# A change to a kernel

A Trainium2 kernel in raw Bass. Each change is traced through the code before it is run; then its result is given, and at the end why.

## The inputs

From the reference program:

~~~python
D_MODEL = 1024
BATCH = 1
SEQ = 512
DEPTH = 2
GRID_W = 64
D_MIX = D_MODEL
ATTN_WIDTH = D_MIX // 2
SSD_WIDTH = D_MIX - ATTN_WIDTH
HEAD_DIM = 64
N_Q_HEADS = ATTN_WIDTH // HEAD_DIM
N_KV_HEADS = 2
KV_WIDTH = N_KV_HEADS * HEAD_DIM
Q_BLOCK = 128
ROPE_THETA = 10000.0
ROPE_AXIS_DIM = HEAD_DIM // 2
SSD_HEAD_DIM = 64
SSD_HEADS = SSD_WIDTH // SSD_HEAD_DIM
SSD_GROUPS = 2
D_STATE = 128
D_CONV = 5
CONV_PAD = D_CONV // 2
CHUNK = 128
CONV_CH = SSD_WIDTH + 2 * SSD_GROUPS * D_STATE
DT_MIN = 0.001
DT_MAX = 0.1
D_IN_PROJ = ATTN_WIDTH + 2 * KV_WIDTH + SSD_WIDTH + CONV_CH + 2 * SSD_HEADS
D_FF = -(-8 * D_MODEL // (3 * 256)) * 256
EPS = 1e-6
CTX_LEN = 256
RMS_EPS = 1e-6
N_MOD = 6
SHORT_W = 3
HY_WIDTH = 512
HY_EMB = 33
HY_FF = 64
HY_FAST = 0.3
HY_SLOW = 1.5
HY_TARGET = 1e-2
HY_SHIFT = 0.05
ML_HEADS = 4
ML_HEAD_DIM = 128
ML_WIDTH = ML_HEADS * ML_HEAD_DIM
ML_CHUNK = 64
IN0_COLS = 3 * HY_WIDTH + 4 * ML_WIDTH + 4 * ML_HEADS
MLA_HEADS = 8
MLA_NOPE = 128
def setup_inputs(seed=0):
    out = dict(first_inputs(seed))
    for name, value in second_inputs(seed + 1).items():
        if name != "x":
            out[name + "_2"] = value
    return out
def setup_inputs(seed=0):
    import zlib
    import numpy as np
    out = dict(_drawn_inputs(seed))
    spreads = {}
    factors = {'q_norm_w': 8.0,
     'k_norm_w': 8.0,
     'conv_b': 3.528,
     'ssd_norm_w': 3.073,
     'norm_ffn_w': 3.036,
     'final_norm_w': 2.734,
     'ctx_2': 2.999,
     'ada_b_0_2': 2.719,
     'norm_mix_0_2': 8.0,
     'norm_ffn_0_2': 31.701,
     'hy_conv_b_2': 8.0,
     'hy_fb1_2': 8.0,
     'hy_fb2_2': 8.0,
     'hy_freq_2': 8.0,
     'ml_norm_g_2': 200.0,
     'ffn_conv_b_0_2': 49.492,
     'ada_b_1_2': 3.098,
     'norm_mix_1_2': 38.583,
     'norm_ffn_1_2': 48.178,
     'mla_q_norm_2': 47.778,
     'mla_kv_norm_2': 59.402,
     'ffn_conv_b_1_2': 64.0,
     'final_norm_2': 24.664,
     'ml_conv_w_2': 8.0,
     'ml_gate_b_2': 3.432}
    for name, (base, spread) in spreads.items():
        noise = np.random.default_rng([zlib.crc32(name.encode()), seed]).standard_normal(out[name].shape)
        drawn = base * np.exp(spread * noise) if base else spread * noise
        out[name] = jnp.asarray(drawn.astype(out[name].dtype))
    for name, factor in factors.items():
        out[name] = (out[name] * factor).astype(out[name].dtype)
    return out
~~~

## The kernel

This version passes the check below. Parts that the changes do not touch are left out, as marked.

~~~python
from contextlib import ExitStack, contextmanager
from itertools import count
import numpy as np
import concourse.bass as bass
from concourse import mybir
F32 = mybir.dt.float32
F32R = mybir.dt.float32r
ALU = mybir.AluOpType
ACT = mybir.ActivationFunctionType
AX = mybir.AxisListType
P = 128
D = 1024
KT = D // P
CTX, SEQ = 256, 512
TOK = CTX + SEQ
LAT = slice(CTX, TOK)
LT = SEQ // P
# ... lines 18 to 45 left out
class Ring:
    def __init__(self, nc, ctx, tiles):
# ... lines 48 to 51 left out
        self.arrived = [ctx.enter_context(nc.semaphore("weights_arrived_even", num=100)),
                        ctx.enter_context(nc.semaphore("weights_arrived_odd", num=101))]
# ... lines 54 to 76 left out
    def products(self, pe, n, outs, pairs, before=None):
        kt, s = self.cols(n) // P, n % 2
        pe.wait_ge(self.split, n + 1)
        for k in range(kt):
            if before:
                before(k)
            m = slice(k * P, (k + 1) * P)
# ... lines 84 to 89 left out
class Modulation:
    def __init__(self, nc, ctx, weights, out, place):
        self.w, self.out, self.tiles = weights, out, weights.shape[0]
# ... lines 93 to 95 left out
        self.arrived = [ctx.enter_context(nc.semaphore("ada_even", num=105)),
                        ctx.enter_context(nc.semaphore("ada_odd", num=106))]
# ... lines 98 to 142 left out
class Rms:
# ... lines 144 to 159 left out
    def bring_back(self, pe):
        t = 0
        for n, (_, w) in enumerate(self.segs):
            for m in range(w // P):
                mm = pe.matmul(self.spread[:, n, m * P:(m + 1) * P], self.cols[:, t:t + 1].broadcast_to([P, P]),
# ... lines 165 to 169 left out
def norm_split(nc, K, src, pair, k0, segs, tiles, size, gain, h, shift=None, keep=None, sums=None):
    hi, lo = pair
    a0, total = segs[0][0], sum(w for _, w in segs)
    span = slice(a0, a0 + total)
# ... lines 174 to 275 left out
class Line:
    def __init__(self, nc, K, R, place, M=None, mix=()):
# ... lines 278 to 282 left out
        self.banks = None
# ... lines 284 to 299 left out
    def slot(self, t, a, w):
        return self.banks[:, 2 * (t % 3):2 * (t % 3) + 2].rearrange("p b c -> p (b c)")[:, a:a + w]
# ... lines 302 to 307 left out
    def run(self, *stages):
        nc = self.nc
        with ExitStack() as ctx:
            self.banks = ctx.enter_context(nc.psum_tensor(unique("banks"), [P, 8, 512], F32))
            self.spread_ps = self.banks[:, 6:8]
# ... lines 313 to 342 left out
class Norm:
    def __init__(self, Z, segs, after):
        self.Z, self.segs, self.after = Z, segs, after
# ... lines 346 to 349 left out
        self.span = slice(a0, a0 + self.n * P)
        self.before = 0
    def use(self, tiles):
        self.before = tiles
    def sums(self, pe):
        Z, S = self.Z, self.Z.K["squares"][:, self.span]
# ... lines 356 to 363 left out
        Z = self.Z
# ... lines 365 to 368 left out
        Z = self.Z
# ... lines 370 to 372 left out
    def bring_back(self, pe):
        Z = self.Z
        pe.wait_ge(Z.rstd_ready, self.rstd0 + 1)
        t = 0
        for n, (_, w) in enumerate(self.segs):
            for m in range(w // P):
                mm = pe.matmul(Z.spread_ps[:, n, m * P:(m + 1) * P],
                               Z.K["rstd_cols"][:, t:t + 1].broadcast_to([P, P]), Z.K["ident"], start=True, stop=True)
# ... lines 381 to 383 left out
        Z = self.Z
# ... lines 385 to 411 left out
        self.Z, self.x, self.span, self.H, self.arrived = Z, x, span, H, arrived
# ... lines 413 to 417 left out
        Z, H, S = self.Z, self.H, self.Z.K["squares"]
# ... lines 419 to 430 left out
        Z, H, S = self.Z, self.H, self.Z.K["squares"][:, self.span]
# ... lines 432 to 444 left out
class Residual(Stage):
    def __init__(self, Z, tiles, rhs, x, segs, gate=None, scaled=False, H=None, squares=False, after=None, kept=None,
                 ada=False, twice=None, shifts=None):
        self.shifts = shifts
        self.Z, self.n, self.rhs, self.x, self.segs, self.gate = Z, tiles, rhs, x, segs, gate
        self.scaled, self.H, self.squares, self.after, self.kept, self.ada = scaled, H, squares, after, kept, ada
# ... lines 451 to 454 left out
        self.span = slice(a0, a0 + sum(w for _, w in segs))
# ... lines 456 to 477 left out
        Z = self.Z
# ... lines 479 to 485 left out
        Z = self.Z
# ... lines 487 to 496 left out
        Z, H = self.Z, self.H
# ... lines 498 to 512 left out
        Z, H = self.Z, self.H
# ... lines 514 to 556 left out
class Up(Stage):
    def __init__(self, Z, f0, H, hid, norm=None, h_base=None, conv=None, ada=False):
        self.Z, self.f0, self.H, self.hid, self.norm, self.h_base, self.conv, self.ada = Z, f0, H, hid, norm, h_base, conv, ada
# ... lines 560 to 568 left out
        if conv:
# ... lines 570 to 581 left out
        Z = self.Z
# ... lines 583 to 595 left out
    def scalar(self, act):
        Z = self.Z
        if self.norm:
            self.norm.root(act)
        if self.conv:
            act.wait_ge(Z.pads_zero, self.pads0 + 1)
        for i in range(HALF):
# ... lines 603 to 607 left out
            if self.conv:
# ... lines 609 to 625 left out
    def vector(self, dve):
        Z, K = self.Z, self.Z.K
# ... lines 628 to 657 left out
        def convolved(i):
            n, t, f = self.first + 2 * i, self.t0 + 2 * i, self.f0 + i
            taps = self.conv[0].rearrange("p (n w) -> p n w", w=3)
            bias = self.conv[1].rearrange("p (n w) -> p n w", w=1)
# ... lines 662 to 706 left out
        if self.conv:
# ... lines 708 to 716 left out
        for i in range(HALF):
            convolved(i) if self.conv else plain(i)
        low(HALF - 1)
class Shifted(Stage):
    def __init__(self, Z, kinds, H, norm, h_base, taps=None, bias=None, held=0, twice=None, keep=None):
        self.Z, self.kinds, self.H, self.norm, self.h_base, self.taps, self.bias = Z, kinds, H, norm, h_base, taps, bias
# ... lines 723 to 725 left out
        self.convs = [j for j, (_, _, conv, _) in enumerate(kinds) if conv is not None]
# ... lines 727 to 738 left out
        Z, H = self.Z, self.H
# ... lines 740 to 754 left out
    def scalar(self, act):
        Z, H = self.Z, self.H
        def finish(j):
            func, home, conv, _ = self.kinds[j]
            if conv is not None:
# ... lines 760 to 766 left out
        for j, (func, home, conv, bias) in enumerate(self.kinds):
# ... lines 768 to 777 left out
            for p, (at, w) in enumerate(H.padded):
                v, a = H.v[p], H.tokens[p][0]
                if conv is not None:
# ... lines 781 to 785 left out
            last.then_inc(Z.gate_raw if conv is not None else Z.drained, 1)
# ... lines 787 to 790 left out
    def vector(self, dve):
        Z, K, H = self.Z, self.Z.K, self.H
# ... lines 793 to 798 left out
        for j, (_, _, conv, _) in enumerate(self.kinds):
# ... lines 800 to 816 left out
            if conv is None:
# ... lines 818 to 821 left out
            dve.tensor_scalar(o, raw[:, lo:lo + span], self.taps[:, conv, 1:2], self.bias[:, conv, 0:1],
                              ALU.mult, ALU.add).then_inc(Z.conv_step, 1)
            dve.wait_ge(Z.conv_step, self.step0 + 2 * m + 1)
            dve.scalar_tensor_tensor(o, raw[:, lo - 1:lo - 1 + span], self.taps[:, conv, 0:1], o,
                                     ALU.mult, ALU.add).then_inc(Z.conv_step, 1)
            dve.wait_ge(Z.conv_step, self.step0 + 2 * m + 2)
            dve.scalar_tensor_tensor(o, raw[:, lo + 1:lo + 1 + span], self.taps[:, conv, 2:3], o,
                                     ALU.mult, ALU.add).then_inc(Z.conv_ready, 1)
class Shifts(Stage):
    def __init__(self, Z, H, shift):
        self.Z, self.H, self.shift = Z, H, shift
        self.hi0 = Z.take("turned_on", 2)
        self.at = slice(H.form.total, H.form.total + 2)
# ... lines 835 to 847 left out
class Twice:
    WIDTH = TOK + SEQ
    def __init__(self, Z, x, weight):
        self.Z, self.x, self.weight = Z, x, weight
# ... lines 852 to 855 left out
        self.after = after
# ... lines 857 to 859 left out
        self.before = tiles
# ... lines 861 to 865 left out
        Z = self.Z
# ... lines 867 to 873 left out
        Z = self.Z
# ... lines 875 to 881 left out
        Z = self.Z
# ... lines 883 to 892 left out
    def spread(self, pe, out, col, n):
        for m in range(n):
            mm = pe.matmul(out[:, m * P:(m + 1) * P], self.cols(col + m, col + m + 1).broadcast_to([P, P]),
# ... lines 896 to 898 left out
        Z = self.Z
# ... lines 900 to 903 left out
        Z = self.Z
# ... lines 905 to 923 left out
        self.Z, self.x, self.kept, self.ready = Z, x, kept, ready
# ... lines 925 to 929 left out
        self.Z = Z
# ... lines 931 to 934 left out
        self.Z, self.x, self.norm, self.weight, self.out = Z, x, norm, weight, out
# ... lines 936 to 956 left out
    def __init__(self, Z, tiles, rhs, form, high, low, rest=None, paired=None, also=None):
        self.also = also
        self.Z, self.n, self.rhs, self.form = Z, tiles, rhs, form
# ... lines 960 to 968 left out
        Z = self.Z
# ... lines 970 to 973 left out
        Z = self.Z
# ... lines 975 to 983 left out
        Z = self.Z
# ... lines 985 to 1001 left out
        self.Z, self.w, self.high, self.low, self.source = Z, w, high, low, source
    def sync(self, sp):
        sp.dma_start(self.w[:], self.source).then_inc(self.Z.mix["values_in"], 16)
class Values(Stage):
    ROWS = [slice(0, 64), slice(64, P)]
    COUNTS = ["values_in", "values_hi", "values_split", "values_ready", "rope_swapped", "rope_step", "rope_turned",
              "rope_hi", "rope_lo"]
    def __init__(self, Z, weights, latents, out, queries, keys, stacked, keys_hi, keys_lo, turned, queries_at):
        self.Z, self.weights, self.latents, self.out = Z, weights, latents, out
# ... lines 1011 to 1014 left out
    def product(self, t):
        n = 2 * ((self.t0 + t) % 3)
        return self.Z.banks[:, n:n + 2]
    def tensor(self, pe):
        Z, on, H = self.Z, self.Z.mix, self.latents
        W = self.weights
# ... lines 1021 to 1037 left out
    def scalar(self, act):
        on, W = self.Z.mix, self.weights
# ... lines 1040 to 1055 left out
        Z, on = self.Z, self.Z.mix
# ... lines 1057 to 1077 left out
def attention(nc, K, heads, keys, scale, score_parts, values, vrows, out):
# ... lines 1079 to 1081 left out
    with ExitStack() as ctx:
        pr = ctx.enter_context(nc.sbuf_tensor(unique("probs"), [P, 2, keys], F32))
        pt = ctx.enter_context(nc.sbuf_tensor(unique("probs_t"), [P, 2, kt, SEQ], F32))
        sm = ctx.enter_context(nc.sbuf_tensor(unique("rows"), [P, 2, 4], F32))
# ... lines 1086 to 1089 left out
        with stage(nc, "scores_ready", "max_ready", "exp_done", "probs_ready", "turned", "turned_copied",
# ... lines 1091 to 1159 left out
            def _(act):
# ... lines 1161 to 1174 left out
                for n in range(NQ):
# ... lines 1176 to 1180 left out
                    act.activation(dst, src, ACT.Exp, bias=sm[:, n % 2, 1:2], scale=scale,
# ... lines 1182 to 1210 left out
                dve.tensor_copy(dst, src)
def weave(*strands):
    due = [(next(s, None), n, s) for n, s in enumerate(strands)]
    while True:
        due = [d for d in due if d[0] is not None]
        if not due:
            return
        at, n, s = min(due, key=lambda d: d[:2])
        due[due.index((at, n, s))] = (next(s, None), n, s)
IN_TILES = ["k", "q0", "q1", "q2", "q3", "v", "dt", "x0", "x1", "x2", "x3", "b0", "b1", "c0", "c1", "z0", "z1", "z2", "z3"]
FIRST_CONV, FIRST_Z = IN_TILES.index("x0"), IN_TILES.index("z0")
STEPS = 32
STATES = [(0, 0), (1, 3), (0, 1), (1, 2), (0, 2), (1, 1)]
BANK_SCORES, BANK_TURNED, BANK_OUT, BANK_BACK, BANK_AUX = 2, 4, 5, 6, 7
class FirstMix(Stage):
    COUNTS = {"k_squared": 5, "head_sums": 5, "k_root": 1, "k_inverted": 1, "k_spread": 1, "k_normed": 1, "q_root": 1,
              "q_inverted": 1, "swapped": 5, "roped": 5, "rope_step": 15, "v_turned": 1, "v_copied": 1,
              "scores": STEPS, "max": STEPS, "max_step": STEPS, "exp": STEPS, "turned": STEPS, "turned_copied": STEPS,
              "mixed": STEPS, "sum_inverted": STEPS, "token_rows": STEPS, "out_turned": 16, "out_hi": 16, "out_lo": 16,
              "pads": 1, "first_tap": 8, "tap": 24, "conv_done": 8, "conv_silu": 2, "z_silu": 1, "dt_abs": 1, "dt_turned": 1,
              "dt_log": 3, "dt_step": 3, "dt_ready": 1, "rows_hi": 1, "rows_lo": 1, "aux_ready": 16, "aux_free": 16,
              "state_weights": 6, "state_scaled": 4, "decays": 8, "decayed": 8, "masked": 8, "diag": 8,
              "diag_exp": 8, "weights": 8, "scaled_c": 8, "y": 8, "skipped": 8, "gated": 4, "mix_squares": 4,
              "mix_sums": 1, "roots": 1, "inverses": 1, "spreads": 2, "finished": 4, "fine_hi": 4, "fine_lo": 4}
    def __init__(self, Z, c, layer, H, norm, h_base):
        self.Z, self.c, self.layer, self.H, self.norm, self.h_base = Z, c, layer, H, norm, h_base
        self.first, self.t0 = Z.take_tiles(len(IN_TILES))
        self.pace = 1.2
        self.on = Z.mix
        norm.use(self.t0)
        at = [0]
        def buf(name, shape, dtype=F32, offset=None):
            size = int(np.prod(shape[1:])) * ROW
            if offset is None:
                offset = at[0]
                at[0] += -(-size // LINE) * LINE
            b = Z.buffer(name, shape, offset, dtype)
            b_at[name] = offset
            return b
        b_at = {}
        self.qkv = buf("qkv", [P, 6, SEQ])
        self.z = buf("gates", [P, 4, SEQ])
        self.conv = buf("conv", [P, 8, SEQ])
        self.att_lo = buf("attention_lo", [P, 4, SEQ], F32R)
        self.att_hi = buf("attention_hi", [P, 4, SEQ], F32R, b_at["qkv"] + SEQ * ROW)
        self.ssd_hi = buf("ssd_hi", [P, 4, SEQ], F32R, b_at["gates"])
        self.ssd_lo = buf("ssd_lo", [P, 4, SEQ], F32R, b_at["conv"])
# ... lines 1258 to 1260 left out
        self.S = buf("states", [P, 2, 3, SEQ])
        self.bt = buf("b_tokens", [P, 2, LT, P])
        self.sc = buf("bc_scores", [P, 2, LT, P])
        self.rows = buf("sum_rows", [P, SEQ], F32R)
# ... lines 1265 to 1275 left out
        self.sel = buf("row_select", [P, 16], F32R)
# ... lines 1277 to 1288 left out
        self.E = buf("decay_rows", [P, 2, 2, SEQ])
        self.CE = buf("scaled_c", [P, 2, 2, 3 * P])
        self.mc = buf("masks_minus_sums", [P, 2, 2, LT, P])
        self.Dg = buf("diagonal", [P, 2, 2, LT, P])
        assert at[0] <= Z.end
    def wait(self, eng, name, n):
        eng.wait_ge(self.on[name], self.COUNTS[name] * self.layer + n)
# ... lines 1296 to 1299 left out
    def bank(self, n):
        return self.Z.banks[:, n]
# ... lines 1302 to 1329 left out
    def tiles_tensor(self, pe):
        Z, on, R = self.Z, self.on, self.Z.R
        for j, name in enumerate(IN_TILES):
# ... lines 1333 to 1340 left out
            for k in range(KT):
# ... lines 1342 to 1349 left out
                m = slice(k * P, k * P + width)
# ... lines 1351 to 1355 left out
    def tiles_scalar(self, act):
        Z, on, R, c = self.Z, self.on, self.Z.R, self.c
# ... lines 1358 to 1361 left out
        for j, name in enumerate(IN_TILES):
# ... lines 1363 to 1368 left out
            if 0 <= m < 8:
# ... lines 1370 to 1373 left out
                act.activation(self.conv[:, m], self.raw[:, m % 2, 0:SEQ], ACT.Identity, scale=taps[:, m, 0:1],
                               bias=bias[:, m, 0:1]).then_inc(on["first_tap"], 1)
            if m in (3, 7):
                yield done + 1.2
                self.wait(act, "conv_done", m + 1)
                part = self.conv[:, m - 3:m + 1]
                act.activation(part, part, ACT.Silu).then_inc(on["conv_silu"], 1)
# ... lines 1381 to 1383 left out
    def tiles_vector(self, dve):
        Z, on, R, K = self.Z, self.on, self.Z.R, self.Z.K
# ... lines 1386 to 1391 left out
        for j, name in enumerate(IN_TILES):
# ... lines 1393 to 1414 left out
            if 0 <= m < 8:
                yield done + 0.5
                o = self.conv[:, m]
# ... lines 1418 to 1426 left out
        Z, on, K = self.Z, self.on, self.Z.K
# ... lines 1428 to 1446 left out
    def rope_tensor(self, pe):
        Z, on, K = self.Z, self.on, self.Z.K
# ... lines 1449 to 1460 left out
        for i in range(5):
# ... lines 1462 to 1469 left out
            if i == 0:
                yield -3.3
                self.wait(pe, "k_inverted", 1)
                for t in range(LT):
                    for m in range(2):
                        mm = pe.matmul(self.bank(BANK_TURNED)[64 * m:64 * m + 64, t * P:(t + 1) * P],
                                       self.rc[:, 2 * t + m:2 * t + m + 1].broadcast_to([P, 64]), K["ident"],
# ... lines 1477 to 1485 left out
    def rope_vector(self, dve):
        Z, on, K, c = self.Z, self.on, self.Z.K, self.c
# ... lines 1488 to 1494 left out
        for d in range(2):
            last = dve.tensor_tensor(self.sel[:, 8 * d:8 * d + 8], ident[:, 32 * d:32 * d + 8],
# ... lines 1497 to 1499 left out
        for i in range(5):
# ... lines 1501 to 1521 left out
            if i == 0:
                for m in range(2):
                    r = slice(64 * m, 64 * m + 64)
# ... lines 1525 to 1535 left out
        on, K = self.on, self.Z.K
# ... lines 1537 to 1587 left out
    def attention_scalar(self, act):
        on = self.on
        def exp(n):
# ... lines 1591 to 1593 left out
            act.activation(self.probs[:, n % 3], self.bank(BANK_SCORES + n % 2), ACT.Exp, bias=self.sm[:, n % 4, 1:2],
# ... lines 1595 to 1622 left out
    def attention_vector(self, dve):
        on = self.on
# ... lines 1625 to 1634 left out
        def rows(n):
# ... lines 1636 to 1653 left out
        for n in range(STEPS):
# ... lines 1655 to 1657 left out
            if n:
                yield self.pace * n + 0.6 + 0.85
                rows(n - 1)
# ... lines 1661 to 1664 left out
        rows(STEPS - 1)
# ... lines 1666 to 1671 left out
    def ssd_tensor(self, pe):
        Z, on, K = self.Z, self.on, self.Z.K
# ... lines 1674 to 1697 left out
        for t in range(LT):
# ... lines 1699 to 1702 left out
            for m in range(4):
                mm = pe.transpose(self.bank(BANK_AUX)[:, m * P:(m + 1) * P], self.conv[:, m, t * P:(t + 1) * P], K["ident"])
            mm.then_inc(on["aux_ready"], 1)
        for g in range(2):
            u = 6 + g
            yield 19.3 + 0.5 * g
            self.wait(pe, "conv_silu", 2)
            self.aux_room(pe, u)
            for t in range(LT):
                mm = pe.transpose(self.bank(BANK_AUX)[:, t * P:(t + 1) * P], self.conv[:, 4 + g, t * P:(t + 1) * P], K["ident"])
            mm.then_inc(on["aux_ready"], 1)
        for g in range(2):
            u = 8 + g
            yield 20.3 + 0.5 * g
            self.aux_room(pe, u)
            for t in range(LT):
                tok = slice(t * P, (t + 1) * P)
                mm = pe.matmul(self.bank(BANK_AUX)[:, tok], self.conv[:, 4 + g, tok], self.conv[:, 6 + g, tok], start=True,
                               stop=True)
# ... lines 1722 to 1727 stand in the diff
                pe.wait_ge(Z.evacuated, self.t0 + len(IN_TILES))
            for d in range(2):
                sel = self.sel[:, 8 * d + h:8 * d + h + 1].broadcast_to([P, P])
                mm = pe.matmul(self.bank(d), sel, self.rows[:], start=True, stop=True)
            mm.then_inc(on["decays"], 1)
        def states(i):
            d, t = STATES[i]
            u = 10 + i
            self.aux_room(pe, u)
            self.wait(pe, "state_weights", i + 1)
            for g in range(2):
                mm = pe.matmul(self.bank(BANK_AUX)[:, 256 * g:256 * g + 256], self.bt[:, g, t],
                               self.xw[:, i % 3, 256 * g:256 * g + 256], start=True, stop=True)
            mm.then_inc(on["aux_ready"], 1)
        def outputs(h):
            r, slot = 64 * (h % 2), h % 2
            if h == 0:
                self.wait(pe, "aux_free", 16)
            self.wait(pe, "weights", h + 1)
            self.wait(pe, "scaled_c", h + 1)
            if h >= 2:
                self.wait(pe, "skipped", h - 1)
            head = slice(64 * h, 64 * h + 64)
            for t in range(LT):
                o = self.bank(BANK_AUX)[r:r + 64, t * P:(t + 1) * P]
                parts = [(self.xdt[:, d, t, head], self.Dg[:, slot, d, t]) for d in range(2)]
                if t:
                    parts.append((self.S[:, 0, t - 1, head], self.CE[:, slot, 0, (t - 1) * P:t * P]))
                if t < LT - 1:
                    parts.append((self.S[:, 1, t, head], self.CE[:, slot, 1, t * P:(t + 1) * P]))
                for n, (x, w) in enumerate(parts):
                    mm = pe.matmul(o, x, w, start=n == 0, stop=n == len(parts) - 1)
            mm.then_inc(on["y"], 1)
        for i in range(6):
            yield 21.3 + 0.5 * i
            states(i)
        h0 = self.head(0)
        yield h0
        decays(0)
        for h in range(8):
            if h + 1 < 8:
                yield self.head(h + 1)
                decays(h + 1)
            yield self.head(h) + 1.1
            outputs(h)
    def norm_tensor(self, pe):
        on, K = self.on, self.Z.K
        yield self.tail() + 0.3
        for g in range(2):
            self.wait(pe, "mix_squares", 2 * g + 2)
# ... lines 1778 to 1785 left out
        for g in range(2):
            for t in range(LT):
                mm = pe.matmul(self.bank(1 - g)[:, t * P:(t + 1) * P],
                               self.ncols[:, 4 * g + t:4 * g + t + 1].broadcast_to([P, P]), K["ident"], start=True,
# ... lines 1790 to 1795 left out
    def ssd_scalar(self, act):
        Z, on, K = self.Z, self.on, self.Z.K
        yield 3.0
        act.activation(self.ea[:], self.c("a_log", self.layer), ACT.Exp).then_inc(on["dt_log"], 1)
        self.wait(act, "dt_abs", 1)
        act.activation(self.dta[:], self.dta[:], ACT.Exp, scale=-1.0).then_inc(on["dt_log"], 1)
# ... lines 1802 to 1805 left out
        act.activation(self.csl[:].rearrange("p a b -> p (a b)"), self.bank(BANK_AUX)[:, 0:64], ACT.Copy, scale=-1.0)
        act.activation(self.wdec[:].rearrange("p n a b -> p (n a b)"), self.bank(BANK_AUX)[:, 64:192],
                       ACT.Exp).then_inc(on["aux_free"], 1)
        yield 4.9
        self.wait(act, "aux_ready", 2)
        act.activation(self.rows[0:64], self.bank(BANK_AUX)[0:64], ACT.Copy).then_inc(on["rows_hi"], 1)
        for g in range(2):
            yield 19.55 + 0.5 * g
            self.wait(act, "aux_ready", 7 + g)
            act.activation(self.bt[:, g], self.bank(BANK_AUX).rearrange("p (t c) -> p t c", t=LT),
                           ACT.Copy).then_inc(on["aux_free"], 1)
        for g in range(2):
            yield 20.55 + 0.5 * g
            self.wait(act, "aux_ready", 9 + g)
            act.activation(self.sc[:, g], self.bank(BANK_AUX).rearrange("p (t c) -> p t c", t=LT),
                           ACT.Copy).then_inc(on["aux_free"], 1)
        for i in range(2):
            yield 21.55 + 0.5 * i
            self.wait(act, "aux_ready", 11 + i)
            act.activation(self.S[:, i, 2 * i], self.bank(BANK_AUX), ACT.Copy).then_inc(on["aux_free"], 1)
        def decay(h):
            self.wait(act, "decays", h + 1)
            if h >= 2:
                self.wait(act, "scaled_c", h - 1)
            act.activation(self.E[:, h % 2], Z.banks[:, 0:2], ACT.Exp).then_inc(on["decayed"], 1)
        def diagonal(h):
            self.wait(act, "diag", h + 1)
            act.activation(self.Dg[:, h % 2], self.Dg[:, h % 2], ACT.Exp).then_inc(on["diag_exp"], 1)
        for h in range(8):
            yield self.head(h) + 0.2
            decay(h)
            yield self.head(h) + 0.5
            diagonal(h)
    def norm_scalar(self, act):
        on, K = self.on, self.Z.K
        for n in range(4):
            yield self.gate(n) + 0.2
            self.wait(act, "gated", n + 1)
            act.activation((self.norm_sq if n >= 2 else self.sq4)[:, n % 2], self.conv[:, n],
                           ACT.Square).then_inc(on["mix_squares"], 1)
        yield self.tail() + 0.5
        self.wait(act, "mix_sums", 1)
        act.activation(self.ncols[:], self.bank(7)[:, 0:8], ACT.Sqrt, scale=1.0 / 256,
                       bias=K["eps"]).then_inc(on["roots"], 1)
        for n in range(4):
            yield self.tail() + 1.2 + 0.2 * n
            self.wait(act, "finished", n + 1)
            act.activation(self.ssd_hi[:, n], self.conv[:, n], ACT.Copy).then_inc(on["fine_hi"], 1)
    def gate(self, n):
        return max(self.done(18) + 0.9 + 0.1 * n, self.head(2 * n + 1) + 2.0)
    def ssd_vector(self, dve):
        Z, on, K, c = self.Z, self.on, self.Z.K, self.c
        step = self.chain(dve, "dt_step")
        yield 2.8
        bias = c("dt_bias", self.layer).unsqueeze(1).broadcast_to([P, LT, 16])
# ... lines 1861 to 1868 left out
        for d in range(2):
            ea = self.ea[:, 8 * d:8 * d + 8].unsqueeze(1).broadcast_to([P, LT, 8])
# ... lines 1871 to 1875 left out
        dve.tensor_tensor(self.rows[64:128], self.bank(BANK_AUX)[0:64], self.rows[0:64].bitcast(F32),
                          ALU.subtract).then_inc(on["rows_lo"], 1)
        self.wait(dve, "rows_lo", 1)
        dve.nop().then_inc(on["aux_free"], 1)
        for t in range(LT):
            u = 2 + t
            yield 12.3 + 0.6 * t
            self.wait(dve, "aux_ready", u + 1)
            for d in range(2):
                by = self.dt[:, t, 8 * d:8 * d + 8].unsqueeze(2).broadcast_to([P, 8, 64])
                last = dve.tensor_tensor(self.xdt[:, d, t].rearrange("p (h c) -> p h c", h=8),
                                         self.bank(BANK_AUX).rearrange("p (h c) -> p h c", h=8), by, ALU.mult)
            last.then_inc(on["aux_free"], 1)
        for i in range(2, 6):
            yield 21.55 + 0.5 * i
            d, t = STATES[i]
            at = self.S[:, d, t if d == 0 else t - 1]
            self.wait(dve, "aux_ready", 11 + i)
# ... lines 1894 to 1900 stand in the diff
            dve.tensor_tensor(self.Dg[:, h % 2], Z.banks[:, 0:2].rearrange("p d (t c) -> p d t c", t=LT),
                              self.mc[:, h % 2], ALU.add).then_inc(on["diag"], 1)
        def weigh(h):
            sc = self.sc[:, h // 4].unsqueeze(1).broadcast_to([P, 2, LT, P])
            self.wait(dve, "diag_exp", h + 1)
            dve.tensor_tensor(self.Dg[:, h % 2], self.Dg[:, h % 2], sc, ALU.mult).then_inc(on["weights"], 1)
        def skip(h):
            r, n = 64 * (h % 2), h // 2
            self.wait(dve, "y", h + 1)
            x = self.conv[r:r + 64, n]
            dve.scalar_tensor_tensor(x, x, c("d_skip", self.layer)[r:r + 64, n:n + 1], self.bank(BANK_AUX)[r:r + 64],
                                     ALU.mult, ALU.add).then_inc(on["skipped"], 1)
        for h in range(8):
            yield self.head(h) + 0.35
            diag(h)
            yield self.head(h) + 0.8
            weigh(h)
            if h:
                yield self.head(h) + 0.9
                skip(h - 1)
        yield self.head(7) + 1.4
        skip(7)
    def norm_vector(self, dve):
        on, c = self.on, self.c
        for n in range(4):
            yield self.gate(n)
            self.wait(dve, "z_silu", 1)
            self.wait(dve, "skipped", 2 * n + 2)
            dve.tensor_tensor(self.conv[:, n], self.conv[:, n], self.z[:, n], ALU.mult).then_inc(on["gated"], 1)
# ... lines 1930 to 1932 left out
        for n in range(4):
            yield self.tail() + 1.1 + 0.2 * n
            self.wait(dve, "spreads", n // 2 + 1)
            self.wait(dve, "mix_squares", n + 1)
            dve.scalar_tensor_tensor(self.conv[:, n], self.conv[:, n], c("ssd_norm_w", self.layer)[:, n:n + 1],
# ... lines 1938 to 1941 left out
    def fine(self, dve, n):
        self.wait(dve, "fine_hi", n + 1)
        dve.tensor_tensor(self.ssd_lo[:, n], self.conv[:, n], self.ssd_hi[:, n].bitcast(F32),
                          ALU.subtract).then_inc(self.on["fine_lo"], 1)
    def ssd_pool(self, pool):
        on, K = self.on, self.Z.K
        masks = K["masks"].unsqueeze(2).broadcast_to([P, 2, LT, P])
        def weighted(i):
            d, t = STATES[i]
            by = self.wdec[:, 0, t, 8 * d:8 * d + 8].unsqueeze(2).broadcast_to([P, 8, 64])
            if i == 0:
                self.wait(pool, "aux_free", 1)
                self.wait(pool, "roped", 5)
            self.wait(pool, "aux_free", 3 + t)
            if i >= 3:
                self.wait(pool, "aux_ready", 8 + i)
            pool.tensor_tensor(self.xw[:, i % 3].rearrange("p (h c) -> p h c", h=8),
                               self.xdt[:, d, t].rearrange("p (h c) -> p h c", h=8), by,
                               ALU.mult).then_inc(on["state_weights"], 1)
        def carried(i):
            d, t = STATES[i]
            src, dst = (t - 1, t) if d == 0 else (t, t - 1)
            self.wait(pool, "aux_free", 9 + i)
            by = self.wdec[:, 1, t, 8 * d:8 * d + 8].unsqueeze(2).broadcast_to([P, 8, 64])
            pool.tensor_tensor(self.S[:, d, dst].rearrange("p (h c) -> p h c", h=8),
                               self.S[:, d, src].rearrange("p (h c) -> p h c", h=8), by,
                               ALU.mult).then_inc(on["state_scaled"], 1)
        def masked(h):
            by = self.csl[:].rearrange("p t (d h) -> p d t h", d=2)[:, :, :, h].unsqueeze(3).broadcast_to([P, 2, LT, P])
            if h >= 2:
                self.wait(pool, "diag", h - 1)
            pool.tensor_tensor(self.mc[:, h % 2], masks, by, ALU.add).then_inc(on["masked"], 1)
        def scaled(h):
            self.wait(pool, "decayed", h + 1)
            if h >= 2:
                self.wait(pool, "y", h - 1)
            g = 6 + h // 4
            pool.tensor_tensor(self.CE[:, h % 2, 0], self.conv[:, g, P:SEQ], self.E[:, h % 2, 0, P:SEQ], ALU.mult)
            pool.tensor_tensor(self.CE[:, h % 2, 1], self.conv[:, g, 0:3 * P], self.E[:, h % 2, 1, 0:3 * P],
                               ALU.mult).then_inc(on["scaled_c"], 1)
        for i in range(3):
            weighted(i)
        for i in range(3, 6):
            weighted(i)
            carried(i - 1)
        carried(5)
        pool.wait_ge(self.Z.evacuated, self.t0 + len(IN_TILES))
        masked(0)
        masked(1)
        for h in range(8):
            scaled(h)
            if h + 2 < 8:
                masked(h + 2)
HY_T, OG_T, MQ_T, MK_T, MV_T = 0, 12, 16, 20, 24
IN2_TILES = 28
ML_HEADS = 4
def gate_sums(nc, K, G, rows, acol, emcol, t, one):
    with ExitStack() as ctx:
        ps = ctx.enter_context(nc.psum_tensor(unique("col_ps"), [P, 2, 8, 64], F32))
        with stage(nc, "dve_step", "abs_ready", "log_ready", "cols_turned", "rows_ready", "act_step") as (
                block, dve_step, abs_ready, log_ready, cols_turned, rows_ready, act_step):
            b, a, M, em = (rows[:, n] for n in range(4))
# ... lines 2004 to 2028 left out
            def _(act):
                chain = Chain(act, act_step)
                act.wait_ge(abs_ready, 1)
                chain.step(act.activation(t[:, 1], t[:, 1], ACT.Exp, scale=-1.0))
                act.activation(t[:, 1], t[:, 1], ACT.Ln, bias=1.0).then_inc(log_ready, 1)
                act.wait_ge(cols_turned, 1)
                act.activation(emcol[:], ps[:, 1, 0:6], ACT.Exp, scale=-1.0)
# ... lines 2036 to 2042 left out
def mlstm(nc, K, c, qk, og, mixed):
    with ExitStack() as ctx:
        def sb(name, shape):
            return ctx.enter_context(nc.sbuf_tensor(unique(name), shape, F32))
        rows = sb("gate_rows", [64, 4, TOK])
# ... lines 2048 to 2050 left out
        Dc = sb("decays", [P, 2, TOK])
        gate_sums(nc, K, mixed[:, 4], rows, acol, emcol, Pw[0:64], Dc[0:64, 0])
        S = sb("scores", [P, 6, TOK])
        vt = sb("v_tokens", [P, 6, 4, P + 1])
        exponents = sb("diagonal_exponents", [P, 2, P])
        part = sb("backward_part", [P, 2, 3, P])
# ... lines 2057 to 2079 left out
        with ExitStack() as c2:
# ... lines 2081 to 2084 left out
            with stage(nc, "rows_spread", "rows_copied", "scores_ready", "scores_copied", "masked", "decays_ready",
                       "weights_ready", "weights_used", "out_done", "dve_step") as (
                    block, rows_spread, rows_copied, scores_ready, scores_copied, masked, decays_ready,
                    weights_ready, weights_used, out_done, dve_step):
                @block.tensor
                def _(pe):
                    def spread(n):
# ... lines 2092 to 2094 left out
                        sel = K["ident"][0:64, 32 * d + h:32 * d + h + 1].broadcast_to([64, P])
                        for seg, (a, w) in enumerate(SEGS):
                            mm = pe.matmul(psb[:, seg, 0:w], sel, rows[:, 2, a:a + w], start=True, stop=True)
# ... lines 2098 to 2128 left out
                def _(act):
# ... lines 2130 to 2151 left out
                    for n, (h, d) in enumerate(RUNS):
                        for m, j in enumerate(ORDER[d]):
# ... lines 2154 to 2157 left out
                            for a, w in spans(d, j, diagonal=False):
                                act.activation(Dc[:, m % 2, a:a + w], Mb[:, n % 2, a:a + w], ACT.Exp,
                                               bias=acol[:, j, r:r + 1])
                            act.wait_ge(masked, q + 1)
                            act.activation(Dc[:, m % 2, j * P:(j + 1) * P], exponents[:, q % 2],
                                           ACT.Exp).then_inc(decays_ready, 1)
# ... lines 2164 to 2170 left out
                def _(dve):
                    chain = Chain(dve, dve_step)
                    chain.step(dve.memset(vt[:, :, :, P:P + 1], 1.0))
                    def mask(q):
# ... lines 2175 to 2180 left out
                        dve.scalar_tensor_tensor(exponents[:, q % 2], Mb[:, n % 2, j * P:(j + 1) * P],
                                                 acol[:, j, r:r + 1], K["mask_f"] if d == 0 else K["mask_b"],
                                                 ALU.add, ALU.add).then_inc(masked, 1)
                    def quotient(n):
# ... lines 2185 to 2193 left out
                        dve.tensor_tensor(part[:] if d else tokens(h), num, dn[:].broadcast_to([P, 2, 3, P]),
                                          ALU.mult).then_inc(out_done, 1)
                        if d:
                            dve.wait_ge(out_done, n + 1)
                            chain.step(dve.tensor_tensor(tokens(h), tokens(h), part[:], ALU.add))
# ... lines 2199 to 2217 left out
        with ExitStack() as c2:
            pt = c2.enter_context(nc.psum_tensor(unique("turn_ps"), [P, 2, 2, 512], F32))
            with stage(nc, "squared", "summed", "root_ready", "inverted", "normed", "turned", "gated") as (
                    block, squared, summed, root_ready, inverted, normed, turned, gated):
# ... lines 2222 to 2228 left out
                def _(dve):
# ... lines 2230 to 2236 left out
                    for h in range(4):
                        x = mixed[:, 4 + h].rearrange("p (i c) -> p i c", i=6)
                        dve.tensor_tensor(x, x, sq[:, h].unsqueeze(2).broadcast_to([P, 6, P]),
                                          ALU.mult).then_inc(normed, 1)
                    for h in range(4):
                        dve.wait_ge(turned, h + 1)
                        dve.scalar_tensor_tensor(mixed[:, 4 + h].rearrange("p (b t) -> p b t", b=2),
                                                 pt[:, h % 2, :, 0:3 * P], c("ml_norm")[:, h:h + 1],
                                                 og[:, h].rearrange("p (b t) -> p b t", b=2),
                                                 ALU.mult, ALU.mult).then_inc(gated, 1)
                @block.tensor
                def _(pe):
                    for h in range(4):
                        pe.wait_ge(normed, h + 1)
                        if h >= 2:
                            pe.wait_ge(gated, h - 1)
# ... lines 2253 to 2256 left out
def hyena(nc, K, c, hy, dram, mixed, high, low):
    HALVES_OF = [(0, CTX), (CTX, SEQ)]
    ORDER = [(1, 0), (1, 1), (0, 0)]
    with ExitStack() as ctx:
        def sb(name, shape):
            return ctx.enter_context(nc.sbuf_tensor(unique(name), shape, F32))
        def over(name, shape, offset):
            return nc.alloc_sbuf_tensor_at(unique(name), shape, F32, offset=offset)
        def held(name, shape):
            at = (nc.sbuf_base + 31) // 32 * 32
            return ctx.enter_context(nc.sbuf_tensor(unique(name), shape, F32, align_bytes=32)), at
# ... lines 2268 to 2277 left out
        I = [sb("ctx_idft", [P, 2, 1, 2, P]), sb("idft", [P, 2, 2, 2, 2 * P])]
        cg = [sb("g_combined", [P, 2, 2, SEQ]) for _ in ORDER]
        ab, ab_at = held("products", [P, 2, 2, 2, SEQ])
        u, r, z, first = (over(name, [rows, TOK], ab_at + n * TOK * ROW)
                          for n, (name, rows) in enumerate((("angle", 64), ("turns", 64), ("positions", 33),
# ... lines 2283 to 2290 left out
        with stage(nc, "mlp_in", "forward_in", "decay_in", "inverse_in", "gated", "mlp_ready", "mlp_read", "angle_ready",
                   "sine_ready", "turned", "turned_copied", "even_ready", "odd_ready", "odd_copied", "even_read",
                   "weights_combined", "filters_ready", "shaped", "spectrum", "y_ready", "left", "left_hi", "left_lo", "dve_step") as (
                block, mlp_in, forward_in, decay_in, inverse_in, gated, mlp_ready, mlp_read, angle_ready,
# ... lines 2295 to 2308 left out
            def _(pe):
# ... lines 2310 to 2337 left out
                pe.wait_ge(gated, 1)
# ... lines 2339 to 2439 left out
            def _(dve):
# ... lines 2441 to 2445 left out
                def angle(n, slot):
# ... lines 2447 to 2456 left out
                    for part in (HI, MID, LO):
                        chain.step(dve.scalar_tensor_tensor(u[:], r[:], -part, u[:], ALU.mult, ALU.add))
# ... lines 2459 to 2464 left out
                def shape(n, slot, seg, t):
                    dve.wait_ge(filters_ready, n + 1)
                    dve.tensor_tensor(fl[seg][:, :, t], pt[:, slot], dc[seg][:, t].unsqueeze(1).broadcast_to([P, 2, SEQ]),
                                      ALU.mult).then_inc(shaped, 1)
                def correct(seg):
                    chain.step(dve.tensor_tensor(tmp[:], pt[0:1, 1, seg], dc[seg][0:1, 0], ALU.mult))
                    x = fl[seg][0:1, :, 0]
                    return dve.tensor_tensor(x, x, tmp[:].unsqueeze(1).broadcast_to([1, 2, SEQ]), ALU.subtract)
# ... lines 2473 to 2496 left out
                dve.tensor_tensor(hy[:, 8:12], hy[:, 8:12], hy[:, 4:8], ALU.mult).then_inc(gated, 1)
# ... lines 2498 to 2533 left out
def mla(nc, K, R, c, down, Hm, X, dram):
    with ExitStack() as ctx:
        def sb(name, shape, dtype=F32):
            return ctx.enter_context(nc.sbuf_tensor(unique(name), shape, dtype, align_bytes=PHASE))
# ... lines 2538 to 2550 left out
        part = lambda n0, segs: (lambda k, n=None: token_tiles(down, segs)(n0 + k, n))
        tile = nc.alloc_sbuf_tensor_at(unique("tile"), [P, 3, TOK], F32, offset=free)
        norm_split(nc, K, part(0, lseg), H, 0, lseg, 3, 3 * P, lambda k, n: c("mla_q_norm")[:, k:k + 1], tile)
        norm_split(nc, K, part(3, SEGS), H, 3, SEGS, 2, 2 * P, lambda k, n: c("mla_kv_norm")[:, k:k + 1], tile)
# ... lines 2555 to 2557 left out
        Z = Line(nc, K, R, 0, mix=Values.COUNTS)
        own, both = form_of(lseg), form_of(SEGS)
        weights = ValueWeights(Z, W, Wh, Wl, dram["mla_uv"])
        uq = Plain(Z, 12, own.operand(H, first=CTX), own, lambda j: Hm[0][:, j], lambda j: Hm[1][:, j], qr, 8,
                   also=weights)
        values = Values(Z, weights, H, vt, qr, kr[:], qs, krh[:], krl[:], turned[:], 8)
        Z.run(weights, uq, values, Plain(Z, 8, both.operand(H, 3), both, kh, lambda j: kl[:, j]))
# ... lines 2565 to 2605 left out
        Z.end, Z.pair_at = self.size, self.size - high
        Z.col_at = Z.pair_at - LINE
        Z.sq_at = Z.col_at - 2 * TOK * ROW
        Z.hidden_at = Z.tmp_at = Z.sq_at - 2 * ROOM * ROW
        Z.raw_at = Z.hidden_at - 2 * ROOM * ROW
        Z.gate_at = Z.raw_at + ROOM * ROW
# ... lines 2612 to 2616 left out
def normed(nc, Z, X, gain, tokens, columns, padded=None, v=None, extra=0):
# ... lines 2618 to 2628 left out
def feed_forward(Z, nc, X, H, norm, h_base, segs, conv=None, gate=None, H2=None, ada=False, down_ada=False,
# ... lines 2630 to 2633 left out
    for half in range(2):
        up = Up(Z, half * HALF, H, hid, norm if half == 0 else None, h_base if half == 0 else None, conv, ada)
        hidden = lambda pe, k, up=up: pe.wait_ge(Z.hidden_split, up.split0 + k + 1)
        down = Residual(Z, KT, rhs, X, segs, gate, scaled=conv is None, H=H2 if half else None, squares=bool(half),
# ... lines 2638 to 2643 left out
        self.Z, self.ins, self.X = Z, ins, X
    def sync(self, sp):
        Z, K, ins, X = self.Z, self.Z.K, self.ins, self.X
# ... lines 2647 to 2664 left out
        self.Z = Z
# ... lines 2666 to 2674 left out
        self.Z, self.conditions = Z, conditions
        self.n = len(Z.M.first) + 1
        Z.M.first[first] = self.n
# ... lines 2678 to 2687 left out
        self.Z, self.c, self.raw, self.gains, self.fine_gain = Z, c, raw, gains, fine_gain
# ... lines 2689 to 2702 left out
def build(nc, ins, places, out, stop=None):
    K = {"stop": stop}
    with ExitStack() as ctx:
        def sb(name, shape):
            return ctx.enter_context(nc.sbuf_tensor(name, shape, F32))
# ... lines 2708 to 2742 left out
        Z = spots.line(nc, K, R, high, M, FirstMix.COUNTS)
# ... lines 2744 to 2799 left out
        Z = spots.line(nc, K, R, wide)
# ... lines 2801 to 2815 left out
        Z = spots.line(nc, K, R, 2 * KT * NARROW * ROW)
# ... lines 2817 to 2870 left out
        S = L // (2 * P)
# ... lines 2872 to 2884 left out
    on = on_partitions
# ... lines 2886 to 2965 left out
~~~

## The check

Each version is built for the chip and then run in the instruction-level simulator with its race detector on. The run must end, and the outputs must be finite and agree with the reference within bounds. A version can fail by a data race, a semaphore race, a deadlock, NaN or inf, wrong values, a read of memory that it has not written, or a refusal by the build. The simulator fills memory that was never written with NaN and refuses most reads of bytes that still belong to an earlier tile.

## Change 1, to the kernel above

~~~diff
--- before.py
+++ after.py
@@ -1722,6 +1722,7 @@
             mm.then_inc(on["aux_ready"], 1)
         def decays(h):
             if h:
+                self.wait(pe, "decayed", h)
                 self.wait(pe, "diag", h)
             else:
                 self.wait(pe, "rows_lo", 1)
@@ -1894,7 +1895,7 @@
             self.wait(dve, "state_scaled", i - 1)
             dve.tensor_tensor(at, at, self.bank(BANK_AUX), ALU.add).then_inc(on["aux_free"], 1)
         def diag(h):
-            self.wait(dve, "decayed", h + 1)
+            self.wait(dve, "decays", h + 1)
             self.wait(dve, "masked", h + 1)
             if h >= 2:
                 self.wait(dve, "y", h - 1)
~~~

### Trace

1. The diff, hunk by hunk.
- Hunk 1, `decays(h)` on TensorE: adds `self.wait(pe, "decayed", h)` for h ≥ 1, before the wait on `diag`. Touches semaphore `decayed` and PSUM banks 0 and 1.
- Hunk 2, `diag(h)` on VectorE: the wait on `decayed` at h + 1 becomes a wait on `decays` at h + 1. Touches banks 0:2, `Dg`, `mc`.

2. Counts. `wait` adds `COUNTS[name] * layer`, and `decays`, `decayed` and `diag` are each 8 a layer. `decays(h)` increments once per head on its last matmul, `mm.then_inc(on["decays"], 1)`. `decay(h)` increments `decayed` once per head. In layer 0 the new TensorE wait asks for 1..7 and the new VectorE wait for 1..8. In layer 1 they ask for 9..15 and 9..16. Each semaphore has one incrementing engine, so every value names one instruction.

3. Users of banks 0 and 1 for head h.
- TensorE writes: `pe.matmul(self.bank(d), sel, self.rows[:], start=True, stop=True)` for d = 0, 1. `sel` is [P, P] and `self.rows` is [P, SEQ], so all 128 partitions and 512 columns of each bank.
- ScalarE reads: `act.activation(self.E[:, h % 2], Z.banks[:, 0:2], ACT.Exp).then_inc(on["decayed"], 1)`, after `self.wait(act, "decays", h + 1)`.
- VectorE reads: `dve.tensor_tensor(self.Dg[:, h % 2], Z.banks[:, 0:2].rearrange(...), self.mc[:, h % 2], ALU.add)`.

4. Does VectorE still read after the write? It waits for `decays` ≥ h + 1, attached to the d = 1 matmul. The Trainium skill ("TensorE: Matmul & The Clock Gate") states that matmuls start and finish in program order, so the d = 0 matmul is complete too. Read-after-write holds.

5. Can TensorE overwrite the banks under a reader? `decays(1)` waits for `decayed` ≥ 1 and `diag` ≥ 1, which are both reads of head 0. `decays(7)` waits for 7 and 7, both reads of head 6. The added wait restores what `diag` used to imply. After head 7, `norm_tensor` writes `self.bank(1 - g)`. It follows `mix_squares`, `gated`, `skipped` ≥ 8 and `y` ≥ 8 in its g = 1 trip, and `outputs(7)` waits for `scaled_c` ≥ 8, which `scaled(7)` raises after `decayed` ≥ 8. TensorE has itself passed that wait in `outputs(7)` if the left-out times place the norm after it.

6. Can the new wait deadlock? `decay(h - 1)` needs `decays` ≥ h, issued earlier on TensorE, and `scaled_c` ≥ h − 2. The old `diag(h - 1)` already waited for `decayed` ≥ h, and TensorE waited on that `diag`. The new edge shortens an existing chain and the VectorE wait became weaker, so no cycle is formed.

7. Are the two readers still ordered? Before, `diag(h)` began only after `decayed` ≥ h + 1, so ScalarE had finished its read. The remaining waits are tested by trip.
- h = 0: `diag(0)` waits for `decays` ≥ 1 and `masked` ≥ 1. `masked(0)` follows only `carried(5)` and `Z.evacuated`. `decay(0)` waits for `decays` ≥ 1 alone. One increment releases both engines.
- h = 1: `masked(1)` is issued before `scaled(0)`, so it carries no `decayed`. VectorE has run `weigh(0)`, which waits for `diag_exp` ≥ 1, a ScalarE instruction placed before `decay(1)`. Both readers hang on `decays` ≥ 2.
- h = 4: `masked(4)` follows `scaled(2)`, giving `decayed` ≥ 3. `y` ≥ 3 comes from `outputs(2)`, again `decayed` ≥ 3. The value needed is 5.
- h = 7: `masked(7)` follows `scaled(5)`, giving 6 against the needed 8.
In the other direction, ScalarE waits on `diag` ≥ h + 1 only in `diagonal(h)`, after `decay(h)`. The yield offsets 0.2 and 0.35 set emission order within each engine and synchronise nothing. No trip orders the two reads.

8. Is a read beside a read a fault? The Trainium skill ("PSUM — Partial Sum Buffer") states that any two different engines on one bank and quadrant at once collide, a ScalarE read with a VectorE read included, and that colliding readers mostly receive wrong data. Both instructions cover banks 0 and 1 on all four quadrants. The kernel is raw Bass, so only the written semaphores guard the banks. This is a PSUM bank conflict from head 0 of layer 0.

9. Remaining buffers. `Dg[:, h % 2]` is still guarded by `y` ≥ h − 1, and `mc` by `masked` and `diag`. `E` keeps its `decayed` and `scaled_c` waits. No operand or shape changes, so the build is unaffected.

10. Weighing. Write-to-read and read-to-write orders on banks 0 and 1 close, and no deadlock or ambiguous count appears. The missing order between `decay(0)` and `diag(0)` is structural and independent of schedule. A pass would require the detector to let a read pair through. The forecast is a data race, reported as a PSUM bank conflict on banks 0 and 1 at the first head.

Verdict before the run: it fails with a data race (chance of passing: 25 in 100).

### Result

The version failed with a data race.

~~~text
PsumBankConflict: PSUM bank conflict (core 0): DVE READ(banks_114) and the earlier Activation READ(banks_114) both use PSUM bank 0, partitions 0-31, and nothing orders them: the earlier instruction is Activation instruction #122 and engine DVE is only synchronized with Activation instructions through #121.
Prior Instruction I-9239 : ACT Activation wait:S[decays]>=1 out=[dt.float32@decay_rows_37_89_set:[[2048, 128], [1, 1024]]] in=[dt.float32@banks_114_set:[[4096, 128], [1, 1024]], 0, 1, 0] func=ActivationFunctionType.Exp  update:S[decayed]++1
Current Instruction I-11276 : DVE TensorTensor wait:S[masked]>=1 out=[dt.float32@diagonal_40_92_set:[[2048, 128], [1, 1024]]] in=[dt.float32@banks_114_set:[[4096, 128], [1, 1024]], dt.float32@masks_minus_sums_39_91_set:[[2048, 128], [1, 1024]]] op=AluOpType.add  update:S[diag]++1
~~~

## Trying a fix

Steps 7 and 8 found it: Activation #122 is `decay(0)`, the DVE read is `diag(0)`, both on bank 0; DVE knows Activation only through #121. A repair must order the reads; making `decay(h)` follow `diag(h)` keeps the early VectorE start, which restoring `decayed` would lose.

~~~diff
--- before.py
+++ after.py
@@ -1827,4 +1827,5 @@
         def decay(h):
             self.wait(act, "decays", h + 1)
+            self.wait(act, "diag", h + 1)
             if h >= 2:
                 self.wait(act, "scaled_c", h - 1)
@@ -1834,5 +1835,5 @@
             act.activation(self.Dg[:, h % 2], self.Dg[:, h % 2], ACT.Exp).then_inc(on["diag_exp"], 1)
         for h in range(8):
-            yield self.head(h) + 0.2
+            yield self.head(h) + 0.4
             decay(h)
             yield self.head(h) + 0.5
~~~

ScalarE now reads after `diag` reaches h + 1, and TensorE waits for `decayed` before the next `diag` can be released, so counts stay exact. The new edge could deadlock if ScalarE work woven after `decay(h)` were needed before `diag(h)`; offset 0.4 places `decay(h)` after 0.35 and before `diagonal(h)`. Left-out strands and layer 1 buffer reuse, which may have leaned on `decayed`, remain the smaller risk. Chance of passing: 88 in 100.

The patched version passed the check.

The run confirms that ordering `diag(h)` before `decay(h)` clears the conflict, with no deadlock or later fault in the simulator; the patched version was not run on a chip. This is a cure that keeps VectorE's early start and gives up ScalarE's: its `Exp` waits for both banks to be read. TensorE's wait on `diag` and the one in `diagonal` are now implied by `decayed` and by `decay`. The offset 0.4 places `decay(h)` only among ScalarE's own strands; the 0.35 belongs to VectorE, and the wait alone orders the two reads. Neither the wait nor the offset was tested alone.

## Why change 1 failed

Two engines may not use one PSUM bank and 32-partition quadrant at once, even when both only read; the rule comes from the Trainium skill ("PSUM — Partial Sum Buffer"). Before the change, `self.wait(dve, "decayed", h + 1)` in `diag` kept the two readers apart.

By that page a chip raises `PSUM_COLLISION` and colliding readers mostly get wrong data when the reads overlap (not run).

The trace in hindsight. Steps 7 and 8 decided it, and the run settles step 10's doubt: the detector refuses a read beside a read.

Step 7 has two false phrases. "follows only `carried(5)` and `Z.evacuated`": `masked(0)` also follows `weighted(0)` to `weighted(5)` and `carried(2)` to `carried(4)`; none waits on `decayed`. "One increment releases both engines": `diag(0)` also needs `masked` ≥ 1. Its bounds 3 and 6 missed the added TensorE wait, which gives `decayed` ≥ 4 at h = 4 and ≥ 7 at h = 7, still below 5 and 8.

Step 5 leaned on left-out times; the printed chain from `mix_squares` ≥ 4 to `y` ≥ 8 suffices. In the patched version TensorE's added wait on `decayed` alone keeps `decays(h + 1)` from overwriting the banks before `decay(h)` has read them, since `diag` no longer implies that ScalarE has read.

To carry over. In raw Bass, when a wait is moved from one PSUM reader's semaphore to the writer's, list every engine that reads the bank and find the wait that orders each pair of readers. A ScalarE read and a VectorE read of one bank and quadrant need an order just as a write and a read do.
